# A change to a kernel

A Trainium2 kernel in raw Bass. Each change is traced through the code before it is run; then its result is given, and at the end why.

## The inputs

From the reference program:

~~~python
D_MODEL = 1024
BATCH = 1
SEQ = 128
DEPTH = 2
DEC_BATCH = 1
DEC_SEQ = 512
PAST_LEN = 128
GRID_W = 64
HEAD_DIM = 64
NA_HEADS = 8
NA_WIDTH = NA_HEADS * HEAD_DIM
FNET_GROUPS = 4
FNET_GROUP_DIM = 128
FNET_WIDTH = FNET_GROUPS * FNET_GROUP_DIM
WIN_ROWS = 8
WIN_COLS = 16
D_FF = 2816
N_SUB = 3
N_MOD = 3 * N_SUB
IN_WIDTH = 3 * NA_WIDTH + FNET_WIDTH + 2 * D_MODEL
Q_BLOCK = 128
ATTN_SCALE = HEAD_DIM ** -0.5
ALPHA = (2 * DEPTH) ** 0.25
BETA = (8 * DEPTH) ** -0.25
LN_EPS = 1e-5
NEG_INF = -1e30
kernel_name = 'hybrid_fnet_natten_macaron_deepnorm_step'
_drawn_inputs = setup_inputs
def setup_inputs(seed: int = 0) -> dict:
    key = jax.random.key(seed)
    ks = jax.random.split(key, 20)
    nrm = lambda k_, shape, s: jax.random.normal(k_, shape, jnp.float32) * s
    return {
        'x_prompt': nrm(ks[0], (BATCH, SEQ, D_MODEL), 1.0),
        'x_sample': nrm(ks[1], (DEC_BATCH, DEC_SEQ, D_MODEL), 1.0),
        'cache_k': nrm(ks[2], (DEC_BATCH, DEPTH, NA_HEADS, PAST_LEN, HEAD_DIM), 1.0),
        'cache_v': nrm(ks[3], (DEC_BATCH, DEPTH, NA_HEADS, PAST_LEN, HEAD_DIM), 1.0),
        'c': nrm(ks[4], (DEC_BATCH, D_MODEL), 1.0),
        'c_ctx': nrm(ks[5], (D_MODEL,), 1.0),
        'w_ada': nrm(ks[6], (DEPTH, D_MODEL, N_MOD * D_MODEL), 0.5 * D_MODEL ** -0.5),
        'b_ada': nrm(ks[7], (DEPTH, N_MOD * D_MODEL), 0.01),
        'ln_g': 1.0 + nrm(ks[8], (DEPTH, N_SUB, D_MODEL), 0.01),
        'ln_b': nrm(ks[9], (DEPTH, N_SUB, D_MODEL), 0.01),
        'w_ff1_up': nrm(ks[10], (DEPTH, D_MODEL, 2 * D_FF), D_MODEL ** -0.5),
        'w_ff1_down': nrm(ks[11], (DEPTH, D_FF, D_MODEL), BETA * D_FF ** -0.5),
        'w_in': nrm(ks[12], (DEPTH, D_MODEL, IN_WIDTH), D_MODEL ** -0.5),
        'rpb': nrm(ks[13], (DEPTH, NA_HEADS, 2 * WIN_ROWS - 1, 2 * WIN_COLS - 1), 0.02),
        'w_fourier': nrm(ks[14], (DEPTH, FNET_WIDTH, D_MODEL), BETA * FNET_WIDTH ** -0.5),
        'w_na_out': nrm(ks[15], (DEPTH, NA_WIDTH, D_MODEL), BETA * NA_WIDTH ** -0.5),
        'w_out': nrm(ks[16], (DEPTH, D_MODEL, D_MODEL), BETA * D_MODEL ** -0.5),
        'w_ff2_up': nrm(ks[17], (DEPTH, D_MODEL, 2 * D_FF), D_MODEL ** -0.5),
        'w_ff2_down': nrm(ks[18], (DEPTH, D_FF, D_MODEL), BETA * D_FF ** -0.5),
    }
def setup_inputs(seed=0):
    import zlib
    import numpy as np
    out = dict(_drawn_inputs(seed))
    spreads = {}
    factors = {'cache_k': 8.0, 'cache_v': 8.0, 'b_ada': 4.264, 'rpb': 8.0, 'w_na_out': 3.68}
    for name, (base, spread) in spreads.items():
        noise = np.random.default_rng([zlib.crc32(name.encode()), seed]).standard_normal(out[name].shape)
        drawn = base * np.exp(spread * noise) if base else spread * noise
        out[name] = __import__('jax').numpy.asarray(drawn.astype(out[name].dtype))
    for name, factor in factors.items():
        out[name] = (out[name] * factor).astype(out[name].dtype)
    return out
~~~

## The kernel

This version passes the check below. Parts that the changes do not touch are left out, as marked.

~~~python
import numpy as np
from contextlib import ExitStack
import concourse.bass as bass
import concourse.mybir as mybir
F32 = mybir.dt.float32
F32R = mybir.dt.float32r
BF16 = mybir.dt.bfloat16
ALU = mybir.AluOpType
ACT = mybir.ActivationFunctionType
AX_X = mybir.AxisListType.X
P = 128
D = 1024
KD = D // P
DEPTH = 2
LAT, CTX = 512, 128
T = LAT + CTX
HT = T // 2
# ... lines 18 to 20 left out
GRID_W, ROWS = 64, LAT // 64
WIN = 16
# ... lines 23 to 27 left out
GROUPS = (8, 8, 6)
QTILE = 16
# ... lines 30 to 36 left out
RW = 64
SEGS = (((0, HT, 0),), ((HT, LAT, 0), (LAT, T, 1)))
ADA_SUB = 3 * KD
# ... lines 40 to 45 stand in the diff
FIRST_ADA = 2 * KD
EARLY = 4
ON_PE = 3
MODS_READY = ((5, 5), (6, 6), (11, 11), (2, 4), (8, 10), (13, 15), (17, 19), (21, 23))
class Count:
    def __init__(self, sem, per_layer, first=0):
        self.sem, self.per_layer, self.first = sem, per_layer, first
        self.base, self.n = first, 0
    def at(self, back=0):
        return self.base + (self.n - back)
    def next(self, k=1):
        self.n += k
        return self.at()
def over(eng, trips, steps, body, met):
    met()
    kept = [(c, c.base, c.n) for c, _ in steps]
    with eng.Fori(0, trips) as i:
        for c, s in steps:
            c.base, c.n = eng.snap(c.at() + i * s), 0
        body(i)
        for c, s in steps:
            assert c.n == s, (c.sem, c.n, s)
    for (c, base, n), (_, s) in zip(kept, steps):
        c.base, c.n = base, n + trips * s
def check_counts(counts):
    for c in counts:
        assert c.at() == c.first + DEPTH * c.per_layer, (c.sem, c.at(), c.first, c.per_layer)
def build(nc, a):
    ctx = ExitStack()
    with ctx:
        def sb(name, shape, dt=F32):
            return ctx.enter_context(nc.sbuf_tensor(name, shape, dt))
# ... lines 78 to 85 stand in the diff
        ada_w = sb("ada_w", [P, 2, D])
        junk = sb("junk", [P, D], BF16)
        csilu = sb("csilu", [P, 2, D])
# ... lines 89 to 97 left out
        mods = [sb(f"mods{s}", [P, 2, ADA_SUB]) for s in range(3)]
# ... lines 99 to 104 left out
        def at(name, off, shape, dt=F32):
            size = 4 * int(np.prod(shape[1:]))
            assert off + size <= zone_bytes, (name, off + size)
            return nc.alloc_sbuf_tensor_at(name, shape, dt, offset=z0 + off)
        Hh = at("Hh", 51200, [P, 8, T], F32R)
        Hl = at("Hl", 71680, [P, 8, T], F32R)
        sg = at("sg", 0, [P, 2, HT])
        hf = at("hf", 2560, [P, 2, HT])
        std = at("std", 33280, [P, 2, HT])
        u32 = at("u32", 35840, [P, 4, HT])
        sq = at("sq", 40960, [P, 4, HT])
        total = at("total", 46080, [P, 2, HT])
        sqtotal = at("sqtotal", 48640, [P, 2, HT])
# ... lines 118 to 123 stand in the diff
        cst = at("cst", 33792, [P, 4, P])
        warm = at("warm", 49152, [P, 1])
        ccol = at("ccol", 49184, [P, KD, 2])
# ... lines 127 to 158 left out
        def bank(u, b, lo, hi, p0=0, p1=P):
            return psum[p0:p1, 2 * (u % 4) + b, lo:hi]
# ... lines 161 to 184 left out
        s_wload = [sem(f"w_loaded{s}") for s in range(2)]
        s_whi = sem("w_hi_done")
        s_wsplit = sem("w_split")
        s_wstart = sem("w_tile_started")
        s_aload = [sem(f"ada_loaded{s}") for s in range(2)]
        s_adone = sem("ada_chunk_done")
# ... lines 191 to 200 left out
        s_init = sem("constants_ready")
        s_full = sem("psum_full")
        s_free = sem("psum_free")
        s_func = sem("function_done")
        s_h = sem("hidden_ready")
        s_dve = sem("vector_step")
        s_mods = sem("mods_ready")
        s_u32 = sem("modulated")
        s_u = sem("u_ready")
# ... lines 210 to 227 left out
        s_pt = sem("probs_transposed")
        s_ptc = sem("probs_copied")
        s_mix = sem("branch_inputs_split")
# ... lines 231 to 243 stand in the diff
            sems = dict(
# ... lines 245 to 252 stand in the diff
            def chunks_of(k):
                for j in range(2):
                    if k < ON_PE:
                        sp.dma_start(first_row[2 * k + j], a["ada_first"][j * ON_PE + k]).then_inc(s_ada0[k], 16)
                    else:
                        sp.dma_start(first_w[2 * k + j], a["ada"][j * KD + k]).then_inc(s_ada0[k], 16)
# ... lines 259 to 262 left out
            def first_tile(s):
                sp.dma_start(w_raw[:, s, :, :], a["wstream"][s]).then_inc(s_wload[s], 16)
# ... lines 265 to 283 left out
            for t in range(2, 20):
                sp.wait_ge(s_wsplit, t - 1)
                sp.dma_start(w_raw[:, t % 2, :, :], a["wstream"][t]).then_inc(s_wload[t % 2], 16)
# ... lines 287 to 291 left out
            with sp.Fori(10, DEPTH * TILES // 2) as j:
                for s in range(2):
                    sp.wait_ge(s_wsplit, j * 2 + (s - 1))
                    sp.dma_start(w_raw[:, s, :, :], a["wstream"][j * 2 + s]).then_inc(s_wload[s], 16)
            for h in range(2):
                for k in range(KD):
                    cols = slice(h * HT, (h + 1) * HT)
                    sp.wait_ge(s_y, DEPTH * PER_LAYER["y"] - 2 * KD + (h * KD + k + 1))
                    sp.dma_start(a["yT"][k][:, cols], X[:, k, cols]).then_inc(s_out, 16)
# ... lines 301 to 307 stand in the diff
                (lh, ll), (rh, rl) = left, right
                pe.matmul(out, lh, rh, start=first, stop=False)
                pe.matmul(out, lh, rl, start=False, stop=False)
                return pe.matmul(out, ll, rh, start=False, stop=last)
            def take(spare=None):
                pe.wait_ge(s_wsplit, tile.at())
# ... lines 314 to 318 left out
            def started(mm, tiles=1):
                mm.then_inc(s_wstart, tiles)
            class Tiles:
                def __init__(self):
                    self.left = 0
                def block(self, n=1):
# ... lines 325 to 330 left out
                def started(self, mm):
                    if self.fresh:
                        started(mm)
                        self.fresh = False
            use_no = [0]
            def next_use():
                pe.wait_ge(s_free, use.at(3))
                use.next()
                use_no[0] += 1
                return use_no[0] - 1
# ... lines 341 to 400 left out
            def down(nk, mh, ml, n0, n1, tiles, ready=None):
                for n in range(n0, n1):
                    u = next_use()
                    mm = stationary(tiles, [bank(u, h, 0, HT) for h in range(2)],
                                    [half(mh, ml, h) for h in range(2)], nk, ready if n == n0 else None)
                    filled(mm)
            def pairs(trips, tiles_per, uses_per, body, extra=()):
                assert tiles_per % 2 == 0 and uses_per % 4 == 0
                start = use_no[0]
                over(pe, trips, [(tile, tiles_per), (use, uses_per), (C["full"], uses_per)]
                     + list(extra), body, pe_met)
                use_no[0] = start + uses_per * trips
# ... lines 413 to 458 left out
            def opening():
# ... lines 460 to 468 left out
                def block_products(t, u, h, k):
                    for b in range(2):
                        wh, wl = [w[:, b * KD + k, :] for w in t]
                        rh, rl = half(Uh, Ul, h)(k)
                        out = bank(u, b, 0, HT)
                        m1 = pe.matmul(out, wh, rh, start=(k == 0), stop=False)
# ... lines 475 to 485 left out
                for k in range(KD):
                    for h in range(2):
                        pe.wait_ge(s_u, C["u"].at() + (2 * k + h + 1))
                        for t in range(2):
                            block_products(tiles[t], us[2 * h + t], h, k)
                late = take(spare_f)
                one(late, 0, 2)
                one(late, 1)
                late = take(spare_h)
# ... lines 495 to 500 stand in the diff
                else:
                    opening()
                for group, size in enumerate(GROUPS):
                    def up(i):
                        tiles = Tiles()
                        for m in range(2):
                            pair = tiles.block(16)
                            for h in range(2):
                                u = next_use()
                                for b in range(2):
                                    for k in range(KD):
                                        wh, wl = [w[:, b * KD + k, :] for w in pair]
                                        rh, rl = half(Uh, Ul, h)(k)
                                        out = bank(u, b, 0, HT)
                                        m1 = pe.matmul(out, wh, rh, start=(k == 0), stop=False)
                                        tiles.started(m1)
# ... lines 517 to 523 stand in the diff
                        pe.wait_ge(s_h, made + max(2 * EARLY if group == 0 else 2, 2 * (k + 1)))
                    if group < 2:
                        pairs(2, 2, 4, lambda i: down(8, Hh, Hl, 0, 4, Tiles(), hidden_ready))
                down_halves(size, Hh, Hl, lambda h, k: hidden_ready(k), [spare_f])
            def attention(hh):
                def pair_evacuated(p):
                    back = next(b for b in range(4) if (use_no[0] - 1 - b) % 4 == p)
                    pe.wait_ge(s_free, use.at(back))
                piece = fourier_pieces()
                f0 = C["fill"].n
                for n in range(STEPS + 2):
                    if n < STEPS:
                        if n == 0:
                            pe.wait_ge(s_free, use.at(T // P))
# ... lines 538 to 668 left out
            def mixing(first):
# ... lines 670 to 705 left out
                def gates(i):
                    tiles = Tiles()
                    for pair in range(2):
                        for m in range(2):
                            blk = tiles.block(16)
                            for h in range(2):
                                u = next_use()
                                for b in range(2):
                                    for k in range(KD):
# ... lines 715 to 717 left out
                                        m1 = pe.matmul(out, wh, rh, start=(k == 0), stop=False)
# ... lines 719 to 725 left out
                        for m in range(2):
                            for h in range(2):
                                u = next_use()
                                for b, src in enumerate(((Yh, Yl), (Oh, Ol))):
                                    for k in range(4):
                                        wh, wl = [w[:, m * 8 + b * 4 + k, :] for w in blk]
                                        rh, rl = half(*src, h)(k)
                                        out = bank(u, b, 0, HT)
                                        m1 = pe.matmul(out, wh, rh, start=(k == 0), stop=False)
# ... lines 735 to 744 left out
            pe.sem_inc(s_wstart, 1)
# ... lines 746 to 750 left out
            mean_of(un)
            variance_of(un)
            assert slot[0] == 0
# ... lines 754 to 760 stand in the diff
                r = raw_slot[0]
                raw_slot[0] ^= 1
                if r == 0:
                    C["wraw"].next(16)
                act.wait_ge(s_wload[r], C["wraw"].at())
                C["whi"].next()
                act.wait_ge(s_wstart, C["whi"].at(back))
                if spare is None:
                    hi = w_hi[:, w_slot[0], :, :]
                    w_slot[0] ^= 1
# ... lines 771 to 793 stand in the diff
                    if k >= 4:
                        act.wait_ge(s_added, C["added"].next())
                    act.activation(sq[:, k % 4, :], X[:, k, h * HT:(h + 1) * HT], ACT.Square).then_inc(s_sq, 1)
                    C["sq"].next()
                C["added"].next(2)
            def deviation(u, h):
                act.wait_ge(s_var, C["var"].next())
                act.activation(std[:, h, :], bank(u, 1, 0, HT), ACT.Sqrt, bias=epsc[:, 0:1]).then_inc(s_std, 1)
# ... lines 802 to 804 left out
            def finish(l, s, h, between=None):
                for k in range(KD):
                    act.wait_ge(s_xn, C["xn"].next())
                    C["u32"].next()
                    if (l, s) != (DEPTH - 1, 2):
                        act.wait_ge(s_u, C["u"].at() + (h * KD + k - 3))
# ... lines 811 to 814 left out
                        act.wait_ge(s_u32, C["u32"].at())
# ... lines 816 to 819 left out
                    for step in (between or {}).get(k, ()):
                        step()
                if h == 1:
# ... lines 823 to 828 stand in the diff
                squares(0)
                deviation(use_no[0], 0)
                if more:
                    round_tile(len(spares))
                act.wait_ge(s_mods, C["mods"].next())
# ... lines 834 to 840 left out
            def gate_half():
                u = use_no[0]
                act.wait_ge(s_full, C["full"].next())
                act.wait_ge(s_free, use.at(1))
                act.activation(sg[:, u % 2, :], bank(u, 1, 0, HT), ACT.Silu).then_inc(s_func, 1)
# ... lines 846 to 908 left out
            def ffn(l, s):
                if l or s:
                    first_up(l, s)
                else:
                    opening()
                for group, size in enumerate(GROUPS):
                    def up(i):
                        for e in range(4):
                            if e % 2 == 0:
                                round_tile()
# ... lines 919 to 929 stand in the diff
                    if group == 1:
                        ada_pair()
                last_products(l, s, [spare_f], not (s and l == DEPTH - 1))
            def attention():
                for n in range(STEPS + 1):
# ... lines 935 to 941 left out
                    if n >= 1:
                        for b in units(n - 1):
                            w = width(b)
                            act.wait_ge(s_pt, C["pt"].next())
# ... lines 946 to 1032 left out
            finish(DEPTH - 1, 2, 1)
            check_counts(C.values())
            act.wait_ge(s_kv, DEPTH * PER_LAYER["kv"])
# ... lines 1036 to 1042 stand in the diff
            def low_tile(spare=None):
                r = raw_slot[0]
                raw_slot[0] ^= 1
                if spare is None:
                    hi, lo = w_hi[:, w_slot[0], :, :], w_lo[:, w_slot[0], :, :]
                    w_slot[0] ^= 1
                else:
# ... lines 1050 to 1055 stand in the diff
            def mark(i, name):
                i.then_inc(C[name].sem, 1)
                C[name].next()
            def free(i):
                i.then_inc(s_free, 1)
                use.next()
                use_no[0] += 1
            def ada_pair(target, where, loaded, at=None):
                for s in range(2):
# ... lines 1065 to 1069 left out
                    i.then_inc(s_adone, 1)
                    C["ada"].next()
                    dve.wait_ge(s_adone, C["ada"].at())
# ... lines 1073 to 1125 left out
                    mark(dve.tensor_tensor(x, x, bank(u, 0, 0, HT), ALU.subtract), "xc")
# ... lines 1127 to 1148 left out
                    mark(dve.tensor_tensor(x, x, std[:, h, :], ALU.mult), "xn")
# ... lines 1150 to 1162 left out
            def last_products(l, s, next_q, spares, more, places):
                nxt = (s + 1) % 3
                dve.wait_ge(s_free, use.at())
# ... lines 1166 to 1173 left out
                add_pair(mods[s], 1, 0)
                between = {k: [lambda pair=pair: add_pair(mods[s], 1, pair)] for pair, k in zip((1, 2), places)}
                if more:
# ... lines 1177 to 1186 stand in the diff
                    dve.wait_ge(s_full, C["full"].next())
                    dve.wait_ge(s_free, use.at())
                    for h in range(2):
                        for lo, hi, v in SEGS[h]:
                            x = X[:, bass.ds(n_of(n), 1), lo:hi].rearrange("p a n -> p (a n)")
                            g = m[:, v, bass.ds(n_of(n) + 2 * KD, 1)]
                            i = dve.scalar_tensor_tensor(x, bank(u, h, lo - h * HT, hi - h * HT), g, x,
# ... lines 1194 to 1204 stand in the diff
                C["full"].next()
                free(dve.tensor_tensor(hf[:, b, :], sg[:, b, :], bank(use_no[0], 0, 0, HT), ALU.mult))
                return b
            def hidden(b, at, h):
                dve.wait_ge(s_free, use.at())
                hh, hl = [t[:, at, h * HT:(h + 1) * HT] for t in (Hh, Hl)]
                if not isinstance(at, int):
                    hh, hl = [t.rearrange("p a n -> p (a n)") for t in (hh, hl)]
                link(dve.tensor_copy(hh, hf[:, b, :]))
# ... lines 1214 to 1219 stand in the diff
                made = [product() for _ in range(2)]
                centre(use_no[0], 1)
                for m, b in enumerate(made):
# ... lines 1223 to 1232 left out
            def opening(chunks):
# ... lines 1234 to 1305 left out
                dve.tensor_scalar(X[:, :, :], X[:, :, :], ALPHA, None, ALU.mult).then_inc(s_scaled, 1)
                dve.wait_ge(s_scaled, 1)
            def ffn(l, s):
# ... lines 1309 to 1318 left out
                for group, size in enumerate(GROUPS):
                    done = EARLY * (group == 0)
                    more_chunks = chunks(chunk)
                    def up(i):
# ... lines 1323 to 1336 stand in the diff
                    if group < 2:
                        down_loop(mods[s], chunks(chunk) if s == 0 else None)
                        chunk += 4 * (s == 0)
# ... lines 1340 to 1346 left out
            def attention(hh):
                recip_at, bias_at = {}, {}
                for n in range(STEPS + 2):
                    if n < STEPS:
                        for i in units(n):
# ... lines 1352 to 1357 left out
                            if j < QB:
                                g, slot = bias_of(h, j)
# ... lines 1360 to 1430 left out
            def mixing(l):
# ... lines 1432 to 1468 left out
                mark(dve.tensor_tensor(Yl[:, :, :], y32[:, :, :], Yh[:, :, :].bitcast(F32), ALU.subtract), "mix")
                def gates(i):
                    for pair in range(2):
# ... lines 1472 to 1484 left out
                        for m in range(2):
                            for h in range(2):
                                u = use_no[0]
                                s = sig[:, m * 2 + h, :, :]
                                dve.wait_ge(s_full, C["full"].next())
                                dve.tensor_tensor(s[:, 0, :], s[:, 0, :], bank(u, 0, 0, HT), ALU.mult)
                                free(dve.tensor_tensor(s[:, 1, :], s[:, 1, :], bank(u, 1, 0, HT), ALU.mult))
                                dve.wait_ge(s_free, use.at())
# ... lines 1493 to 1496 left out
                                mark(dve.tensor_tensor(ml, s[:, 0, :], mh.bitcast(F32), ALU.subtract), "mrg")
                start = use_no[0]
                over(dve, 2, [(use, 16), (C["full"], 16), (C["func"], 8), (C["mrg"], 8), (C["ada"], 8),
                              (C["dve"], 16 + 12), (C["whi"], 6)], gates, dve_met)
                use_no[0] = start + 32
# ... lines 1502 to 1507 stand in the diff
            for l in range(DEPTH):
                ffn(l, 0)
                mixing(l)
                ffn(l, 2)
            centre(use_no[0], 1)
# ... lines 1513 to 1525 stand in the diff
    deg = 2 * np.pi / LAT
    tok = (np.arange(LAT) % ROWS) * GRID_W + np.arange(LAT) // ROWS
# ... lines 1528 to 1531 left out
    def blocks(bs):
        for i in range(0, len(bs), 16):
            tiles.append(np.stack(bs[i:i + 16], axis=1))
    def ffn(up, dn):
        first = 0
        for size in GROUPS:
            for m in range(first, first + size):
                blocks([block(up, k, c) for c in (m, FF // P + m) for k in range(KD)])
            blocks([block(dn, k, n) for n in range(KD) for k in range(first, first + size)])
            first += size
# ... lines 1542 to 1546 left out
        for hh in range(2):
# ... lines 1548 to 1563 left out
    for kind, j in ((0, 0), (1, 1), (2, 3)):
# ... lines 1565 to 1579 left out
    ada = x["w_ada"].transpose(0, 2, 1).reshape(DEPTH * 3 * ADA_SUB, P, D)
# ... lines 1581 to 1611 left out
    return tuple(np.ascontiguousarray(v) for v in (y_p, y_s, nk.reshape(shape), nv.reshape(shape)))
# ... lines 1613 to 1621 left out
~~~

## The check

Each version is built for the chip and then run in the instruction-level simulator with its race detector on. The run must end, and the outputs must be finite and agree with the reference within bounds. A version can fail by a data race, a semaphore race, a deadlock, NaN or inf, wrong values, a read of memory that it has not written, or a refusal by the build. The simulator fills memory that was never written with NaN and refuses most reads of bytes that still belong to an earlier tile.

## Change 1, to the kernel above

~~~diff
--- before.py
+++ after.py
@@ -40,6 +40,8 @@
 TILES = 92
 USES = 204
 PIECES = 11
+OPERANDS = (("part", 0), ("sum", 0), ("sum", 1), ("part", 1), ("sum", 2), ("sum", 3), ("part", 3))
+SEVEN = 14
 BIAS_STEP = {1: 0, 2: 1, 3: 2, 5: 3, 6: 4, 7: 5}
 HALFW = LAT // 2
 FREQS = [0, 1, 2, 3] + list(range(8, 260))
@@ -78,8 +80,10 @@
         def sem(name):
             return ctx.enter_context(nc.semaphore(name))
         X = sb("X", [P, KD, T])
+        u0 = -(-nc.sbuf_base // 32) * 32
         Uh = sb("Uh", [P, KD, T], F32R)
         Ul = sb("Ul", [P, KD, T], F32R)
+        sums_at = [nc.alloc_sbuf_tensor_at(f"sums{i}", [P, KD, T], F32, offset=u0 + i * 4 * KD * T) for i in range(2)]
         w_raw = sb("w_raw", [P, 2, 16, P])
         w_hi = sb("w_hi", [P, 2, 16, P], F32R)
         w_lo = sb("w_lo", [P, 2, 16, P], F32R)
@@ -118,6 +122,21 @@
         def spare(name, hi, lo):
             return at(name + "_hi", hi, [P, 16, P], F32R), at(name + "_lo", lo, [P, 16, P], F32R)
         spare_f = spare("spare_f", 5120, 13312)
+        snaps = at("snaps", 5120, [P, 4, HT])
+        Th = at("Th", 10240, [P, 4, 4, HT], F32R)
+        Tl = at("Tl", 30720, [P, 4, 4, HT], F32R)
+        def two_rows(blocks):
+            return blocks.rearrange("p (a b) n -> p a (b n)", a=2)
+        def operand(w, j, s):
+            b = (16 * s + 4 * j) % 32
+            return w[:, :, :, :].rearrange("p s b n -> p (s b) n")[:, b:b + 4, :]
+        def part(r, q):
+            return two_rows(w_raw[:, r, 4 * q:4 * q + 4, :])
+        def part_sum(j):
+            return sums_at[j // 2][:, 2 * (j % 2):2 * (j % 2) + 2, HT:HT + 256]
+        def operand_source(r, j):
+            kind, q = OPERANDS[j]
+            return part(r, q) if kind == "part" else part_sum(q)
         spare_h = spare("spare_h", 61440, 81920)
         spare_v = spare("spare_v", 66048, 76288)
         spare_o = [spare("spare_o0", 0, 8192), spare("spare_o1", 16384, 24576)]
@@ -231,13 +250,25 @@
         s_mrg = sem("merged_split")
         s_kv = sem("kv_stored")
         s_out = sem("y_stored")
+        s_wsum = sem("weight_sum_ready")
+        s_ophi = sem("operand_hi_done")
+        s_opsplit = sem("operand_split")
+        s_prod = sem("product_done")
+        s_snap = sem("product_copied")
+        s_late = sem("late_gate_summed")
+        s_add = sem("value_summed")
+        s_tsum = sem("token_sum_step")
+        s_thi = sem("token_sum_hi_done")
+        s_tlow = sem("token_sum_split")
         def pe_met():
             nc.tensor.sem_inc(s_stands["pe"], 1)
         def act_met():
             nc.scalar.sem_inc(s_stands["act"], 1)
         def dve_met():
             nc.vector.sem_inc(s_stands["dve"], 1)
-        s_stands = {e: sem("wait_taken_" + e) for e in ("pe", "act", "dve")}
+        def pool_met():
+            nc.gpsimd.sem_inc(s_stands["pool"], 1)
+        s_stands = {e: sem("wait_taken_" + e) for e in ("pe", "act", "dve", "pool")}
         block = ctx.enter_context(nc.Block())
         def make(which, **other):
             per = dict(PER_LAYER)
@@ -245,8 +276,10 @@
                 tile=s_wstart, use=s_free, full=s_full, func=s_func, h=s_h, mods=s_mods, u32=s_u32,
                 sum=s_sum, added=s_added, sqsum=s_sqsum, var=s_var, std=s_std, u=s_u, mean=s_mean, xc=s_xc, sq=s_sq, xn=s_xn, y=s_y, att=s_att, max=s_max,
                 sc=s_sc, exp=s_exp, of=s_of, fill=s_fill, fev=s_fev, pt=s_pt, ptc=s_ptc, o=s_o, mix=s_mix, mrg=s_mrg,
-                kv=s_kv, ada=s_adone, dve=s_dve, wraw=s_wload[0], whi=s_whi)
-            first = dict(use=4, tile=1, ada=1, u=2 * KD, u32=2 * KD, mrg=4) | other
+                kv=s_kv, ada=s_adone, dve=s_dve, wraw=s_wload[0], whi=s_whi, wsum=s_wsum,
+                ophi=s_ophi, opsplit=s_opsplit, prod=s_prod, snap=s_snap, late=s_late, add=s_add,
+                tsum=s_tsum, thi=s_thi, tlow=s_tlow, wraw0=s_wload[0], wraw1=s_wload[1])
+            first = dict(use=4, tile=1, ada=1, u=2 * KD, u32=2 * KD, mrg=4, add=1) | other
             return {k: Count(sems[k], per[k], first.get(k, 0)) for k in which}
         @block.sync
         def _(sp):
@@ -301,7 +334,7 @@
             sp.wait_ge(s_out, 16 * 2 * KD)
         @block.tensor
         def _(pe):
-            C = make("tile use full h u mean sum sqsum var att sc max exp pt ptc o of fill fev mix mrg".split(), u=0)
+            C = make("tile use full h u mean sum sqsum var att sc max exp pt ptc o of fill fev mix mrg opsplit prod snap tlow".split(), u=0)
             tile, use = C["tile"], C["use"]
             slot = [0]
             def products(out, left, right, first, last):
@@ -495,6 +528,39 @@
                 one(late, 0, 1)
                 one(late, 1)
                 C["u"].next(2 * KD)
+            def seven_products(i):
+                def moving(t, k0, h):
+                    return lambda k: tuple(x[:, k0 + k, h * HT:(h + 1) * HT] for x in t)
+                def summed(j):
+                    return lambda k: (Th[:, j, k, :], Tl[:, j, k, :])
+                U = (Uh, Ul)
+                for _ in range(2):
+                    u, v = next_use(), next_use()
+                    x, y, z = bank(u, 0, 0, HT), bank(u, 1, 0, HT), bank(v, 0, 0, HT)
+                    order = ((x, moving(U, 0, 0), True, 0), (y, summed(0), True, 0), (x, summed(1), False, 1),
+                             (z, moving(U, 4, 0), True, 0), (x, summed(2), False, 3), (y, moving(U, 4, 1), False, 2),
+                             (x, summed(3), False, 4))
+                    for j, (out, mv, start, copied) in enumerate(order):
+                        if copied:
+                            pe.wait_ge(s_snap, C["snap"].at(-copied))
+                        if j < 6:
+                            pe.wait_ge(s_opsplit, C["opsplit"].next())
+                        else:
+                            pe.wait_ge(s_wsplit, tile.at())
+                            tile.next()
+                        hi, lo = operand(w_hi, j, slot[0]), operand(w_lo, j, slot[0])
+                        for k in range(4):
+                            rh, rl = mv(k)
+                            m1 = pe.matmul(out, hi[:, k, :], rh, start=(start and k == 0), stop=False,
+                                           skip_group_check=not start)
+                            if (j, k) == (0, 0):
+                                started(m1)
+                            pe.matmul(out, hi[:, k, :], rl, start=False, stop=False, skip_group_check=not start)
+                            mm = pe.matmul(out, lo[:, k, :], rh, start=False, stop=(k == 3),
+                                           skip_group_check=not start)
+                        mm.then_inc(s_prod, 1)
+                        C["prod"].next()
+                    C["snap"].next(4)
             def ffn(pending):
                 if pending:
                     first_up()
@@ -517,7 +583,15 @@
                                         pe.matmul(out, wh, rl, start=False, stop=False)
                                         mm = pe.matmul(out, wl, rh, start=False, stop=(k == KD - 1))
                                 filled(mm)
-                    pairs(size // 2 - (EARLY // 2 if group == 0 else 0), 2, 4, up)
+                    if group == 0:
+                        pairs((size - EARLY) // 2, 2, 4, up)
+                    else:
+                        if group == 1:
+                            pe.wait_ge(s_tlow, C["tlow"].next(4))
+                        start = use_no[0]
+                        over(pe, size // 2, [(tile, 2), (use, 4), (C["prod"], 14), (C["opsplit"], 12), (C["snap"], 8)],
+                             seven_products, pe_met)
+                        use_no[0] = start + 2 * size
                     made = C["h"].at()
                     C["h"].next(2 * size)
                     def hidden_ready(k):
@@ -754,7 +828,7 @@
             check_counts(C.values())
         @block.scalar
         def _(act):
-            C = make("use full func mods u32 u xc sq added var std xn y att max exp pt ptc o mrg ada kv wraw whi".split())
+            C = make("use full func mods u32 u xc sq added var std xn y att max exp pt ptc o mrg ada kv wraw whi wsum prod snap late add tsum".split())
             use = C["use"]
             w_slot, raw_slot = [0], [0]
             def round_tile(back=0, spare=None):
@@ -771,23 +845,108 @@
                 else:
                     hi = spare[0][:, :, :]
                 act.activation(hi, w_raw[:, r, :, :], ACT.Copy).then_inc(s_whi, 1)
+            op_raw = [0]
+            def round_operand(j):
+                if j == 0:
+                    r = raw_slot[0]
+                    raw_slot[0] ^= 1
+                    op_raw[0] = r
+                    if r == 0:
+                        C["wraw"].next(16)
+                    act.wait_ge(s_wload[r], C["wraw"].at())
+                    C["whi"].next()
+                if OPERANDS[j][0] == "sum":
+                    act.wait_ge(s_wsum, C["wsum"].next())
+                act.activation(two_rows(operand(w_hi, j, w_slot[0])), operand_source(op_raw[0], j), ACT.Copy)\
+                    .then_inc(s_ophi if j < 6 else s_whi, 1)
+            def first_operands():
+                act.wait_ge(s_wstart, C["whi"].at(-1))
+                for j in range(4):
+                    round_operand(j)
+            def other_operands():
+                act.wait_ge(s_wstart, C["whi"].at(-1))
+                for j in range(4, 7):
+                    round_operand(j)
+            def copy_product(n, bank_):
+                act.activation(snaps[:, n, :], bank_, ACT.Copy).then_inc(s_snap, 1)
+                C["snap"].next()
+            def seven_products(prepare, s):
+                u = use_no[0]
+                x, y = bank(u, 0, 0, HT), bank(u, 1, 0, HT)
+                def product_done():
+                    act.wait_ge(s_prod, C["prod"].next())
+                if s == 1:
+                    ada_chunk(s)
+                product_done()
+                act.wait_ge(s_add, C["add"].at(1))
+                copy_product(0, x)
+                prepare(0)
+                product_done()
+                copy_product(1, y)
+                prepare(1)
+                product_done()
+                act.wait_ge(s_add, C["add"].at())
+                copy_product(2, x)
+                prepare(2)
+                product_done()
+                prepare(3)
+                product_done()
+                act.wait_ge(s_func, C["func"].at())
+                copy_product(3, x)
+                prepare(4)
+                if s == 0:
+                    ada_chunk(s)
+                product_done()
+                prepare(5)
+                act.wait_ge(s_late, C["late"].next())
+                act.wait_ge(s_free, use.at())
+                act.activation(sg[:, 1, :], snaps[:, 3, :], ACT.Silu).then_inc(s_func, 1)
+                C["func"].next()
+                product_done()
+                act.activation(sg[:, 0, :], x, ACT.Silu).then_inc(s_func, 1)
+                C["func"].next()
+                prepare(6)
+                C["add"].next(2)
+                use.next(2)
+                use_no[0] += 2
+            def seven_run(size):
+                other_operands()
+                def trip(i):
+                    seven_products(round_operand, 1)
+                    seven_products(round_operand, 0)
+                def next_tile(j):
+                    if j == 3:
+                        round_tile()
+                start, n = use_no[0], size // 2 - 1
+                over(act, n, [(use, 4), (C["prod"], 14), (C["snap"], 8), (C["late"], 2), (C["add"], 4), (C["func"], 4),
+                              (C["wsum"], 8), (C["ada"], 2), (C["wraw"], 16), (C["whi"], 2)], trip, act_met)
+                use_no[0] = start + 4 * n
+                seven_products(round_operand, 1)
+                seven_products(next_tile, 0)
+            def round_token_sums(k):
+                act.wait_ge(s_tsum, C["tsum"].next(10))
+                act.activation(Th[:, :, k, :], snaps[:, :, :], ACT.Copy).then_inc(s_thi, 1)
             def down_tiles(with_ada):
-                def trip(i):
+                for i in range(2):
                     round_tile()
                     if with_ada:
                         ada_pair()
-                    round_tile()
-                over(act, 2, [(C["wraw"], 16), (C["whi"], 2)] + [(C["ada"], 2)] * with_ada, trip, act_met)
+                    if i == 0:
+                        round_tile()
+                    else:
+                        first_operands()
             def load_ada(chunk, s):
                 act.dma_start(ada_w[:, s, :], a["ada"][chunk]).then_inc(s_aload[s], 16)
             def ada_pair():
                 for s in (1, 0):
-                    c = C["ada"].at()
-                    if not isinstance(c, int):
-                        c = act.snap(c)
-                    act.wait_ge(s_adone, c)
-                    load_ada(c + FIRST_ADA, s)
-                    C["ada"].next()
+                    ada_chunk(s)
+            def ada_chunk(s):
+                c = C["ada"].at()
+                if not isinstance(c, int):
+                    c = act.snap(c)
+                act.wait_ge(s_adone, c)
+                load_ada(c + FIRST_ADA, s)
+                C["ada"].next()
             def squares(h):
                 for k in range(KD):
                     act.wait_ge(s_xc, C["xc"].next())
@@ -823,6 +982,7 @@
                     C["u"].next(2 * KD)
             def last_products(l, s, spares, more):
                 round_tile()
+                act.wait_ge(s_free, use.at())
                 for i, spare in enumerate(spares):
                     round_tile(1 + i, spare)
                 skip(KD // 2 + 1)
@@ -919,11 +1079,13 @@
                             gate_half()
                             if e == 0:
                                 ada_pair()
-                    start = use_no[0]
-                    n = size // 2 - (EARLY // 2 if group == 0 else 0)
-                    over(act, n, [(use, 4), (C["full"], 4), (C["func"], 4), (C["ada"], 2), (C["wraw"], 16),
-                                  (C["whi"], 2)], up, act_met)
-                    use_no[0] = start + 4 * n
+                            if e % 2 == 1:
+                                round_token_sums(2 * i + e // 2)
+                    if group == 0:
+                        for i in range((size - EARLY) // 2):
+                            up(i)
+                    else:
+                        seven_run(size)
                     if group < 2:
                         down_tiles(s == 0)
                         skip(KD)
@@ -1036,7 +1198,7 @@
             act.wait_ge(s_aload[0], (DEPTH * 3 * ADA_SUB // 2 + 1) * 16)
         @block.vector
         def _(dve):
-            C = make("use full func h mods u32 u mean sum sq sqsum added std xc xn att kv max sc exp of fill fev pt o mix mrg ada dve whi".split())
+            C = make("use full func h mods u32 u mean sum sq sqsum added std xc xn att kv max sc exp of fill fev pt o mix mrg ada dve whi ophi prod snap add thi".split())
             use = C["use"]
             use_no = [0]
             w_slot, raw_slot = [0], [0]
@@ -1050,6 +1212,25 @@
                     hi, lo = [w[:, :, :] for w in spare]
                 dve.wait_ge(s_whi, C["whi"].next())
                 dve.tensor_tensor(lo, w_raw[:, r, :, :], hi.bitcast(F32), ALU.subtract).then_inc(s_wsplit, 1)
+            op_raw = [0]
+            def low_operand(j):
+                if j == 0:
+                    op_raw[0] = raw_slot[0]
+                    raw_slot[0] ^= 1
+                if j < 6:
+                    dve.wait_ge(s_ophi, C["ophi"].next())
+                else:
+                    dve.wait_ge(s_whi, C["whi"].next())
+                dve.tensor_tensor(two_rows(operand(w_lo, j, w_slot[0])), operand_source(op_raw[0], j),
+                                  two_rows(operand(w_hi, j, w_slot[0])).bitcast(F32), ALU.subtract)\
+                    .then_inc(s_opsplit if j < 6 else s_wsplit, 1)
+            def first_operands():
+                for j in range(4):
+                    low_operand(j)
+            def split_token_sums(k):
+                dve.wait_ge(s_thi, C["thi"].next())
+                dve.tensor_tensor(Tl[:, :, k, :], snaps[:, :, :], Th[:, :, k, :].bitcast(F32), ALU.subtract)\
+                    .then_inc(s_tlow, 1)
             def link(i):
                 i.then_inc(s_dve, 1)
                 dve.wait_ge(s_dve, C["dve"].next())
@@ -1177,10 +1358,10 @@
                     between[0] = [low_tile] + between[0] + [low_tile]
                 normalise(0, between, not more)
                 add_pair(mods[s], 1, 3)
-            def down(m, n_of, count, ada):
+            def down(m, n_of, count, ada, lows):
                 for n in range(count):
                     if n % 2 == 0:
-                        low_tile()
+                        lows[n // 2]()
                     if n == 1 and ada is not None:
                         ada()
                     u = use_no[0]
@@ -1194,11 +1375,9 @@
                                                          ALU.mult, ALU.add)
                     free(i)
             def down_loop(m, ada=None):
-                start = use_no[0]
-                over(dve, 2, [(use, 4), (C["full"], 4), (C["whi"], 2)]
-                     + ([(C["ada"], 2), (C["dve"], 3)] if ada else []),
-                     lambda i: down(m, lambda n: i * 4 + n, 4, (lambda: ada(i)) if ada else None), dve_met)
-                use_no[0] = start + KD
+                for i in range(2):
+                    down(m, lambda n: i * 4 + n, 4, (lambda: ada(i)) if ada else None,
+                         (low_tile, low_tile if i == 0 else first_operands))
             def product():
                 b = use_no[0] % 2
                 dve.wait_ge(s_func, C["func"].next())
@@ -1214,6 +1393,55 @@
                 mark(dve.tensor_tensor(hl, hf[:, b, :], hh.bitcast(F32), ALU.subtract), "h")
             def evacuate(at, h):
                 hidden(product(), at, h)
+            def hidden_half(at, h):
+                dve.wait_ge(s_func, C["func"].next())
+                hh, hl = [t[:, at, h * HT:(h + 1) * HT].rearrange("p a n -> p (a n)") for t in (Hh, Hl)]
+                link(dve.tensor_tensor(hh, sg[:, h, :], hf[:, h, :], ALU.mult))
+                i = dve.tensor_tensor(hf[:, h, :], sg[:, h, :], hf[:, h, :], ALU.mult)
+                if h == 0:
+                    i.then_inc(s_free, 2)
+                    use.next(2)
+                    use_no[0] += 2
+                    dve.wait_ge(s_free, use.at())
+                else:
+                    link(i)
+                mark(dve.tensor_tensor(hl, hf[:, h, :], hh.bitcast(F32), ALU.subtract), "h")
+            def seven_products(at, prepare, between=None):
+                y, z = bank(use_no[0], 1, 0, HT), bank(use_no[0] + 1, 0, 0, HT)
+                for j in range(4):
+                    prepare(j)
+                dve.wait_ge(s_h, C["h"].at())
+                dve.wait_ge(s_snap, C["snap"].at(-1))
+                dve.wait_ge(s_prod, C["prod"].at(-4))
+                mark(dve.tensor_tensor(hf[:, 0, :], snaps[:, 0, :], z, ALU.add), "add")
+                if between is not None:
+                    between()
+                for j in range(4, 6):
+                    prepare(j)
+                dve.wait_ge(s_snap, C["snap"].at(-3))
+                dve.wait_ge(s_prod, C["prod"].at(-6))
+                mark(dve.tensor_tensor(hf[:, 1, :], snaps[:, 2, :], y, ALU.add), "add")
+                dve.wait_ge(s_add, C["add"].at())
+                hidden_half(at, 1)
+                hidden_half(at, 0)
+                prepare(6)
+                C["snap"].next(4)
+                C["prod"].next(7)
+            def seven_run(size, more_chunks):
+                for j in range(4, 7):
+                    low_operand(j)
+                def trip(i):
+                    seven_products(bass.ds(i * 2, 1), low_operand, lambda: more_chunks(i))
+                    seven_products(bass.ds(i * 2 + 1, 1), low_operand)
+                def next_tile(j):
+                    if j == 3:
+                        low_tile()
+                start, n = use_no[0], size // 2 - 1
+                over(dve, n, [(use, 4), (C["prod"], 14), (C["snap"], 8), (C["add"], 4), (C["func"], 4), (C["h"], 4),
+                              (C["ada"], 2), (C["dve"], 6 + 3), (C["ophi"], 12), (C["whi"], 2)], trip, dve_met)
+                use_no[0] = start + 4 * n
+                seven_products(bass.ds(2 * n, 1), low_operand, lambda: more_chunks(n))
+                seven_products(bass.ds(2 * n + 1, 1), next_tile)
             def first_up(chunks):
                 low_tile(spare_f)
                 low_tile(spare_h)
@@ -1323,14 +1551,15 @@
                         for m in range(2):
                             low_tile()
                             for h in range(2):
-                                evacuate(bass.ds(i * 2 + (m + done), 1), h)
+                                evacuate(i * 2 + (m + done), h)
                                 if (m, h) == (0, 0):
                                     more_chunks(i)
-                    start = use_no[0]
-                    n = (size - done) // 2
-                    over(dve, n, [(use, 4), (C["full"], 4), (C["func"], 4), (C["h"], 4), (C["ada"], 2),
-                                  (C["dve"], 4 + 3), (C["whi"], 2)], up, dve_met)
-                    use_no[0] = start + 4 * n
+                            split_token_sums(2 * i + m)
+                    if group == 0:
+                        for i in range((size - done) // 2):
+                            up(i)
+                    else:
+                        seven_run(size, more_chunks)
                     chunk += size - done
                     if group == 0:
                         finish_gate(mods[s], l * (3 * ADA_SUB) + (s * ADA_SUB + 2 * KD), 0.5)
@@ -1502,6 +1731,7 @@
                 finish_gate(mods[1], l * (3 * ADA_SUB) + (ADA_SUB + 2 * KD), 1.0)
                 last_products(l, 1, l * (3 * ADA_SUB) + 2 * ADA_SUB, spare_o, True, (0, 5))
             dve.drain().then_inc(s_free, 4)
+            dve.sem_inc(s_add, 1)
             dve.sem_inc(s_mrg, 4)
             dve.memset(ones[:, :], 1.0 / D)
             dve.memset(epsc[:, :], LN_EPS).then_inc(s_init, 1)
@@ -1513,13 +1743,87 @@
             normalise(1, last=True)
             C["dve"].next(2 * KD)
             check_counts(C.values())
+        @block.gpsimd
+        def _(pool):
+            C = make("wsum opsplit snap late tsum tlow wraw0 wraw1".split())
+            def step(i, name):
+                i.then_inc(C[name].sem, 1)
+                return C[name].next()
+            def token_sums(k):
+                (h11, l11), (h12, l12), (h21, l21), (h22, l22) = [
+                    [x[:, k + 4 * half, h * HT:(h + 1) * HT].bitcast(F32) for x in (Uh, Ul)]
+                    for half in range(2) for h in range(2)]
+                t1, t2, t3, t4 = [snaps[:, j, :] for j in range(4)]
+                def done(out, a, b, op, after=None):
+                    if after is not None:
+                        pool.wait_ge(s_tsum, after)
+                    return step(pool.tensor_tensor(out, a, b, op), "tsum")
+                if C["tlow"].at():
+                    pool.wait_ge(s_tlow, C["tlow"].at())
+                C["tlow"].next()
+                n1 = done(t1, h12, h11, ALU.subtract)
+                n3 = done(t3, h22, h12, ALU.subtract)
+                n1 = done(t1, t1, l12, ALU.add, n1)
+                n3 = done(t3, t3, l22, ALU.add, n3)
+                n1 = done(t1, t1, l11, ALU.subtract, n1)
+                n3 = done(t3, t3, l12, ALU.subtract, n3)
+                n2 = done(t2, t3, h11, ALU.add, n3)
+                n2 = done(t2, t2, l11, ALU.add, n2)
+                n4 = done(t4, h21, t2, ALU.subtract, n2)
+                done(t4, t4, l21, ALU.add, n4)
+            def weight_sums(r):
+                pool.wait_ge(s_wload[r], C[f"wraw{r}"].next(16))
+                if not isinstance(C["opsplit"].at(), int) or C["opsplit"].at():
+                    pool.wait_ge(s_opsplit, C["opsplit"].at())
+                C["opsplit"].next(6)
+                n1 = step(pool.tensor_tensor(part_sum(0), part(r, 2), part(r, 3), ALU.add), "wsum")
+                pool.wait_ge(s_wsum, n1)
+                n2 = step(pool.tensor_tensor(part_sum(1), part_sum(0), part(r, 0), ALU.subtract), "wsum")
+                step(pool.tensor_tensor(part_sum(2), part(r, 0), part(r, 2), ALU.subtract), "wsum")
+                pool.wait_ge(s_wsum, n2)
+                step(pool.tensor_tensor(part_sum(3), part(r, 1), part_sum(1), ALU.subtract), "wsum")
+            def late_gate():
+                pool.wait_ge(s_snap, C["snap"].next(4))
+                step(pool.tensor_tensor(snaps[:, 3, :], snaps[:, 3, :], snaps[:, 1, :], ALU.add), "late")
+            def seven_run(size, r):
+                weight_sums(r)
+                def trip(i):
+                    weight_sums(r ^ 1)
+                    late_gate()
+                    weight_sums(r)
+                    late_gate()
+                over(pool, size // 2 - 1, [(C["wsum"], 8), (C["opsplit"], 12), (C["snap"], 8), (C["late"], 2),
+                                           (C["wraw0"], 16), (C["wraw1"], 16)], trip, pool_met)
+                weight_sums(r ^ 1)
+                late_gate()
+                late_gate()
+            def ffn(n, t0):
+                pool.wait_ge(s_u, 2 * KD * n + 2 * KD)
+                if t0 == 0:
+                    pool.wait_ge(s_init, 4)
+                pool.wait_ge(s_wstart, t0 + EARLY + 2)
+                for k in range(4):
+                    token_sums(k)
+                pool.wait_ge(s_wstart, t0 + GROUPS[0] + 2)
+                t = t0
+                for group, size in enumerate(GROUPS):
+                    if group > 0:
+                        for r in range(2):
+                            C[f"wraw{r}"].n = 16 * ((t + 1 - r) // 2)
+                        seven_run(size, t % 2)
+                    t += size + -(-size * KD // 16)
+            for l in range(DEPTH):
+                ffn(3 * l, l * TILES)
+                ffn(3 * l + 2, l * TILES + TILES - 33)
+            check_counts([C[k] for k in ("wsum", "opsplit", "snap", "late", "tsum", "tlow")])
 NORMS = 3 * 2 * KD
 UNITS = HEADS * (QB + 1)
 PER_LAYER = dict(
-    tile=TILES, use=USES, full=USES - 6, func=112, h=88, mods=3, u32=NORMS, u=NORMS, mean=6, sum=6, sqsum=6,
+    tile=TILES, use=USES, full=USES - 6 - 4 * SEVEN, func=112, h=88, mods=3, u32=NORMS, u=NORMS, mean=6, sum=6, sqsum=6,
     added=6 * (KD - 2), var=6, std=6, xc=NORMS, sq=NORMS, xn=NORMS, y=NORMS, att=96, sc=UNITS, max=UNITS, exp=UNITS,
     pt=UNITS, ptc=UNITS, o=UNITS, of=UNITS, fill=2 * PIECES, fev=2 * PIECES, mix=1, mrg=2 * KD, kv=64,
-    ada=3 * ADA_SUB, dve=423, wraw=8 * TILES, whi=TILES)
+    ada=3 * ADA_SUB, dve=451, wraw=8 * TILES, whi=TILES, wsum=8 * SEVEN, ophi=12 * SEVEN, opsplit=12 * SEVEN,
+    prod=14 * SEVEN, snap=8 * SEVEN, late=2 * SEVEN, add=4 * SEVEN, tsum=80, thi=8, tlow=8, wraw0=0, wraw1=0)
 def block(w, k, m):
     return w[k * P:(k + 1) * P, m * P:(m + 1) * P]
 def weight_stream(w):
~~~

### Trace

1. The hunks in order.
 - Constants: the `OPERANDS` table and `SEVEN`.
 - `sums_at`: aliases over `Uh` and `Ul`.
 - Zone tensors: `snaps` 5120..10240, `Th` 10240..30720, `Tl` 30720..51200, with the helpers `operand`, `part` and `part_sum`.
 - Ten semaphores, a fourth `s_stands` entry, and new Counts.
 - PE: `seven_products` for groups 1 and 2.
 - ACT: operand rounding, product copies, `seven_run`, token-sum rounding, an unrolled `down_tiles`, a split ada load, and one new wait in `last_products`.
 - DVE: the matching low parts, sums and hidden halves, and an unrolled `down_loop`.
 - GpSimd: a new block. `PER_LAYER` is updated.

2. Is the algebra right? Blocks are ordered `b*KD + k`, so parts 0..3 are A11, A12, A21, A22. The pool makes S1=A21+A22, S2=S1-A11, S3=A11-A21, S4=A12-S2. Token sums are t1=B12-B11, t3=B22-B12, t2=t3+B11, t4=B21-t2.
 - Bank x goes A11·B11, +S2·t2, +S3·t3, +A22·t4, which ends as C21.
 - y is S1·t1, then +S4·B22. z is A12·B21.
 - snaps0+z is C11. snaps2+y is C12. snaps3+snaps1 is C22.
 The b=1 row is the gate, so `sg[0]=Silu(x)` and `sg[1]=Silu(snaps3)` are right, and `hf` holds the linear halves. The signs agree.

3. PSUM. x, y and z lie in three banks, and each has one `start=True`. The Trainium skill (PSUM) says a first matmul clears has_written bits over its own bank alone, so resuming x with start False adds. PE rewrites x after snap+1, +3 and +4, and y after snap+2. ACT copies in the order 0, 1, 2, 3, so each count names its copy. DVE reads z after prod+4 and y after prod+6, and neither bank is written later in that product. The next product has uses u+2 and u+3. `next_use` holds it until the use four back is freed; DVE frees two at once, after `hidden_half(at, 0)` has waited for the Silu of x. No two engines meet in a bank.

4. The operand ring. `b = (16*s+4*j)%32` gives, for s=1, blocks 16, 20, 24, 28, 0, 4, 8: no wrap inside an operand and 28 distinct blocks. The slot is not toggled, so operand j of the next tile replaces operand j of this one; ACT writes it only after product j is done. At the end `next_tile(3)` fills blocks 16s..16s+15 after product 3. The following down tile, in the other slot, waits for the first down tile to start, and PE completes in order, so operands 4..6 are finished with. At the start, operands 0..3 go to the slot of down tile t-2, guarded by `whi.at(-1)` = t+1. Operands 4..6 cover tile t-1 and wait for t+2, which is tile t started. Of the operands, tile t needs only `s_opsplit` one higher to start, so the wait for operands 4..6 does not circle.

5. Raw slots. The load of tile t+2 waits for `s_wsplit` of tile t, signalled at j=6. The pool's last read of that slot makes S4, used at j=5, and is therefore earlier. Pool counters `16*((t+1-r)//2)`: t=12 gives 96, 96; t=13 gives 112 and 96. Both equal the earlier loads in each slot.

6. Sums in U12. `HT:HT+256` of rows 0..3 is B12, high and low. PE's moving operands from `Uh` and `Ul` in the seven products are B11, B21 and B22 only. Group 0 reads B12; the pool waits `t0+8+2`, which is the first down tile started, so those matmuls are complete. Reuse waits 6 per tile on `s_opsplit`; the sums are j=1,2,4,5, each read by ACT and then DVE before that count. The wsum order 1, 2, 3, 4 matches ACT's order of waits. The address rests on `u0` being Uh's true start: the base after X, rounded to 32, with 20480 bytes between the two tensors.

7. Does the pool deadlock? Order: ws0, then ws1, late0, ws2, late1. ws1 needs opsplit 6, given by `other_operands` once PE has started. late0 needs four copies of product 0; copy 3 needs prod 5 and the earlier `s_func`. ws2 needs opsplit 12, reached by `prepare(5)` in product 0, which stands before ACT's `s_late` wait. Last: ws(r^1) and two lates. For size 8, sums are 1+6+1 and lates 6+2; for size 6 both total 6.

8. Snap reuse. Copy 0 waits add.at(1): before product t add is 1+2t, so 2t is the previous first sum. Copy 2 waits 1+2t, the previous second. snaps1 is read by the late gate, already awaited. snaps3 is held by `s_func`. For the first product these were the token sums, which DVE finished before `s_tlow` let PE begin. `sg` is rewritten after `s_free` reaches `use.at()`, the last read of the prior product.

9. DVE halves. `hf` is rewritten after `s_h` reaches its count, and the two sums are awaited by `s_add`. Half 1 links twice; half 0 links once and uses `s_free` for the other. That makes 3 per product, 6+3 per trip; dve rises 28, which is 451. Other constants for 28 products per layer: prod 196, snap 112, add 56, wsum 112, ophi 168, late 28. Full loses 56. All agree.

10. Token sums. Is each in-place step ordered between Q7 cores? Every dependent `done` waits on its own step's count, and the cores keep their partitions. k+1 waits for `s_tlow`. Snaps begin after `t0+EARLY+2`, so the spare tiles below 32768 are consumed. `Tl` covers `std`, `u32`, `sq` and the totals, all dead once U is ready. tsum is 40 per ffn, 80 per layer. ACT's `round_token_sums(0)` comes after gate halves of tile 4, so it cannot block PE's start of that tile.

11. The ada split. Slot 1 loads at the start of the odd call, before DVE's pair needs it. Slot 0 loads in the second product, when DVE has consumed the old slot 0 in the first. Two per trip, as counted.

12. Down and spares. Down rounds three tiles plus the first four operands; DVE's `lows` match, one at n=0 and one at n=2. The new wait in `last_products` comes after one round and asks only for uses DVE frees before its own `last_products`; it protects `snaps` and `Th` from `spare_f`. In mixing, the exact ACT use count is left out. Also unseen are the other contributors to `s_init` that should bring it to 4, the homes of `first_w` and `first_row`, and any other caller of `down`.

13. GpSimd touches only SBUF, with fp32 operands and bitcast F32R reads, as it may. Loop bodies advance each Count by the listed step on all four engines.

14. No fault is found on the printed lines. The riskiest access is the pool writing weight sums inside U12; `pool.wait_ge(s_wstart, t0 + GROUPS[0] + 2)` together with the `s_opsplit` wait closes it. What remains is the unseen `s_init` total, which could make a hang, and overlaps in the opening. A pass is forecast.

Verdict before the run: it passes the check (chance of passing: 77 in 100).

### Result

The version passed the check. It also gave the right result on a Trainium2 chip.

## Why change 1 passed

A near version failed with a data race:

~~~text
RaceCondition: Single-core race (core 0)
WRITE(w_hi) without proper synchronization with prior op READ(w_hi) which is PE instruction #6919, but this WRITE is only synchronized with PE instructions through #6915.
Prior Instruction I-5705 :  PE Matmult out=[dt.float32@psum_set+512:[[4096, 128], [1, 320]]] in=[dt.float32r@Hl_52_set+320:[[5120, 128], [1, 320]], dt.float32r@w_hi_set:[[4096, 128], [1, 128]]] start_tensor_calc=False stop_tensor_calc=False tile_size=(128, 128) tile_position=(0, 0) 
[cut]
~~~

From that version to this one:

~~~diff
--- before.py
+++ after.py
@@ -128,6 +128,7 @@
         def two_rows(blocks):
             return blocks.rearrange("p (a b) n -> p a (b n)", a=2)
-        def operand(w, j):
-            return w[:, :, :, :].rearrange("p s b n -> p (s b) n")[:, 4 * j:4 * j + 4, :]
+        def operand(w, j, s):
+            b = (16 * s + 4 * j) % 32
+            return w[:, :, :, :].rearrange("p s b n -> p (s b) n")[:, b:b + 4, :]
         def part(r, q):
             return two_rows(w_raw[:, r, 4 * q:4 * q + 4, :])
@@ -548,5 +549,5 @@
                             pe.wait_ge(s_wsplit, tile.at())
                             tile.next()
-                        hi, lo = operand(w_hi, j), operand(w_lo, j)
+                        hi, lo = operand(w_hi, j, slot[0]), operand(w_lo, j, slot[0])
                         for k in range(4):
                             rh, rl = mv(k)
@@ -857,5 +858,5 @@
                 if OPERANDS[j][0] == "sum":
                     act.wait_ge(s_wsum, C["wsum"].next())
-                act.activation(two_rows(operand(w_hi, j)), operand_source(op_raw[0], j), ACT.Copy)\
+                act.activation(two_rows(operand(w_hi, j, w_slot[0])), operand_source(op_raw[0], j), ACT.Copy)\
                     .then_inc(s_ophi if j < 6 else s_whi, 1)
             def first_operands():
@@ -1221,6 +1222,6 @@
                 else:
                     dve.wait_ge(s_whi, C["whi"].next())
-                dve.tensor_tensor(two_rows(operand(w_lo, j)), operand_source(op_raw[0], j),
-                                  two_rows(operand(w_hi, j)).bitcast(F32), ALU.subtract)\
+                dve.tensor_tensor(two_rows(operand(w_lo, j, w_slot[0])), operand_source(op_raw[0], j),
+                                  two_rows(operand(w_hi, j, w_slot[0])).bitcast(F32), ALU.subtract)\
                     .then_inc(s_opsplit if j < 6 else s_wsplit, 1)
             def first_operands():
@@ -1769,6 +1770,6 @@
                 n2 = done(t2, t3, h11, ALU.add, n3)
                 n2 = done(t2, t2, l11, ALU.add, n2)
-                n4 = done(t4, t2, h21, ALU.subtract, n2)
-                done(t4, t4, l21, ALU.subtract, n4)
+                n4 = done(t4, h21, t2, ALU.subtract, n2)
+                done(t4, t4, l21, ALU.add, n4)
             def weight_sums(r):
                 pool.wait_ge(s_wload[r], C[f"wraw{r}"].next(16))
~~~

The easiest place to break is the lookahead into `w_hi`. While PE still works through down tile t-1, ACT's `first_operands` writes operands 0 to 3 of tile t, and its only wait on PE there is `act.wait_ge(s_wstart, C["whi"].at(-1))`. That value is t+1. With the initial increment it means tile t-1 has started, so tile t-2 is finished and tile t-1 is not.

The write must therefore land in tile t-2's slot, and `b = (16 * s + 4 * j) % 32` puts it there. Operands 4 to 6 wrap into the other slot, and `other_operands` waits for t+2, when tile t has started.

The near version's `operand(w, j)` always began at block 0. The message shows a PE read of `w_hi_set` at offset 0 with `Hl` moving, which is a down product in slot 0. The `w_hi` write was ordered only through #6915, not #6919. The write is likely ACT's operand 0, and #6915 likely the started matmul of tile t-1; the message prints neither. The rule comes from the code's wait counts, with PE's in-order matmul completion from the Trainium skill on TensorE.

The near version also formed t4 with the opposite sign, as t2 - B21, although x adds A22·t4 and needs B21 - t2. Its wrong values were not run to; this version has `h21, t2`.

The trace in hindsight. The forecast was right. Step 4 decided it: it placed operands 0 to 3 in the slot of tile t-2 behind t+1, and 4 to 6 behind t+2, exactly the point at which the near version raced. Step 2 recomputed the signs, which covers the near version's other error. The final ranking named the weight sums in `U12` as the riskiest access, while the near run failed in `w_hi`; step 4 had closed that too. The pass settles the doubts of step 12 on left-out lines: the `s_init` total of 4, the homes of `first_w` and `first_row`, and mixing's use count. It also bears out step 6's reliance on `u0`.

To carry over. When an operand ring replaces whole-tile slots, work out for each early write which tile its wait proves finished, and check for both slot parities that the written blocks belong to that tile.
